# A change to a kernel

A Trainium2 kernel in raw Bass. Each change is traced through the code before it is run; then its result is given, and at the end why.

## The inputs

From the reference program:

~~~python
D_MODEL = 1024
BATCH = 1
SEQ = 1024
DEPTH = 2
DEC_BATCH = 8
DEC_SEQ = 16
PAST_LEN = 1024
CHUNK = 64
A_HEADS = 8
A_KV_HEADS = 2
A_GROUP = A_HEADS // A_KV_HEADS
HEAD_DIM = 64
A_Q = A_HEADS * HEAD_DIM
A_KV = A_KV_HEADS * HEAD_DIM
WINDOW = 128
WIN_CHUNKS = WINDOW // CHUNK
ROPE_DIM = HEAD_DIM // 4
ROPE_THETA = 500000.0
CONV_CH = D_MODEL // 2
CONV_W = 31
M_HEADS = 4
M_WIDTH = D_MODEL
M_DIM = M_WIDTH // M_HEADS
QK_CONV_W = 4
D_FF = 4 * D_MODEL
EVEN_IN = A_Q + 2 * A_KV + 2 * CONV_CH
EVEN_MIX = A_Q + CONV_CH
ODD_IN = 4 * M_WIDTH + 2 * M_HEADS
N_EVEN = (DEPTH + 1) // 2
N_ODD = DEPTH // 2
EPS = 1e-6
kernel_name = 'hybrid_streaming_swa_conformer_mlstm_step'
~~~

The reference program's inputs, by name, type and shape:

~~~text
x_prompt: float32 [1, 1024, 1024]
x_sample: float32 [8, 16, 1024]
cache_swa_k: float32 [1, 8, 128, 2, 64]
cache_swa_v: float32 [1, 8, 128, 2, 64]
state_conv: float32 [1, 8, 30, 512]
state_qk_conv: float32 [1, 8, 3, 2048]
state_mlstm_C: float32 [1, 8, 4, 256, 256]
state_mlstm_n: float32 [1, 8, 4, 256]
state_mlstm_m: float32 [1, 8, 4]
norm_mix_g: float32 [2, 1024]
norm_ffn_g: float32 [2, 1024]
norm_out_g: float32 [1024]
w_in_even: float32 [1, 1024, 1792]
attn_sink: float32 [1, 8]
conv_w: float32 [1, 31, 512]
conv_b: float32 [1, 512]
conv_ln_g: float32 [1, 512]
conv_ln_b: float32 [1, 512]
w_out_even: float32 [1, 1024, 1024]
w_in_odd: float32 [1, 1024, 4104]
qk_conv_w: float32 [1, 4, 2048]
qk_conv_b: float32 [1, 2048]
gate_b_i: float32 [1, 4]
gate_b_f: float32 [1, 4]
mlstm_norm_g: float32 [1, 1024]
w_out_odd: float32 [1, 1024, 1024]
w_ff1: float32 [2, 1024, 4096]
w_ff2: float32 [2, 4096, 1024]
~~~

## The kernel

This version passes the check below. Parts that the changes do not touch are left out, as marked.

~~~python
import concourse.bass as bass
from concourse import mybir
from contextlib import ExitStack
F32 = mybir.dt.float32
F32R = mybir.dt.float32r
ALU = mybir.AluOpType
ACT = mybir.ActivationFunctionType
AX = mybir.AxisListType.X
P = 128
D = 1024
KT = D // P
TP = 1024
NB, TB = 8, 16
T = TP + NB * TB
NT = 3
# ... lines 16 to 18 left out
CH = 64
NCH = TP // CH
HD = 64
WIN = 128
SK = WIN + TB
# ... lines 24 to 26 left out
CT = 4
# ... lines 28 to 39 left out
BURST = 4
# ... lines 41 to 43 left out
MD = 256
MA = MD + 1
# ... lines 46 to 48 left out
QH = QW - 1
# ... lines 50 to 73 left out
C_LB = C_LG + CT
C_SINK = C_LB + CT
C_SINKS = C_SINK + 4
# ... lines 77 to 81 left out
NCOL = C_MH + MH * 16
K_ID, K_ONE, K_PERM, K_CAUS, K_BLK = range(5)
# ... lines 84 to 95 left out
NSINK = 2
# ... lines 97 to 99 left out
def build(nc, t):
    es = ExitStack()
    with es:
        def sb(name, shape, dt=F32):
            return es.enter_context(nc.sbuf_tensor(name, shape, dt))
        def sem(name):
            return es.enter_context(nc.semaphore(name))
        cols = sb("cols", [P, NCOL])
# ... lines 108 to 112 left out
        a_hi = sb("a_hi", [P, KT, T], F32R)
        with nc.sbuf_tensor("a_lo", [P, KT, T], F32R) as a_lo:
# ... lines 115 to 118 left out
        mid = sb("mid", [P, 6784])
        with nc.sbuf_tensor("h_hi", [P, FK, T], F32R) as h_hi, nc.sbuf_tensor("h_lo", [P, FK, T], F32R) as h_lo:
            pass
        high = sb("high", [P, HIGH])
        psum = es.enter_context(nc.psum_tensor("psum", [P, 8, 512], F32))
        ident = mats[:, K_ID, :]
        ones = mats[:, K_ONE, :]
        x = low[:, 0:KT * T].rearrange("p (k t) -> p k t", k=KT)
        def carve(buf):
            at = [0]
            def take(*shape):
                n = 1
                for s in shape:
                    n *= s
                v = buf[:, at[0]:at[0] + n]
                at[0] += n
                if len(shape) == 2:
                    v = v.rearrange("p (a b) -> p a b", a=shape[0])
                if len(shape) == 3:
                    v = v.rearrange("p (a b c) -> p a b c", a=shape[0], b=shape[1])
                return v
            return take
        take = carve(mid)
# ... lines 142 to 144 left out
        take = carve(low)
# ... lines 146 to 148 left out
        take = carve(high)
        qT = take(4, T)
        kT = take(T)
        v128 = take(NCH, P)
        kc = take(NB, SK)
        take = carve(high)
        hst = take(CT, NB, HP)
        take = carve(high[:, T:])
        toep = take(RING, REACH, P)
        take = carve(high[:, 5 * T:])
        shifted = take(CT * NG, REACH * PH)
        taps_rev = take(CT, CW)
        same = take(GC)
        last_u = take(CT, HP)
        take = carve(mid)
        cos, sin, za, zs = take(T), take(T), take(T), take(T)
        vc = take(NB, P)
        v16 = take(NB, P)
        take = carve(mid)
        take(2, 4, CH)
# ... lines 169 to 178 stand in the diff
        take = carve(low)
        mq, mk, mo, mv = take(2, T), take(2, T), take(2, T), take(2, T)
        ks = take(MD)
        take = carve(high)
        vaug = take(NLC + 1, MA)
        qext = take(2, QEXT)
        qx = take(2, NB, P)
        cst = take(2, MA)
        csl = take(NCS, 2 * MA)
        kwm = sb("kwm", [P, 2, MD])
        qs = kwm.rearrange("p a b -> p (a b)").rearrange("p (a b c) -> p a b c", a=2, b=4)
        take = carve(high)
        gz, gt, glf, gb, gg, gd, gm, gp = [take(T) for _ in range(8)]
        take = carve(mid)
# ... lines 193 to 212 left out
        cols_in, mats_in, cs_tab_in, cache_in, hist_in = [sem(n) for n in (
            "cols_in", "mats_in", "cos_sin_in", "cache_in", "hist_in")]
        x_in = [sem(f"x_in{k}") for k in range(KT)]
        w_in = [sem(f"w_in{s}") for s in range(2)]
        split_step, w_high, w_split = sem("split_step"), sem("w_high"), sem("w_split")
        block_done, evicted = sem("block_done"), sem("evicted")
        a_free = sem("activations_read")
        sq_done, ssq_done = sem("sq_done"), sem("ssq_done")
        aux_done, aux_read, rsum_done, rbc_done = [sem(n) for n in ("aux_done", "aux_read", "rsum_done", "rbc_done")]
        hi_done, lo_done, hsq_done, h_done = [sem(n) for n in ("hi_done", "lo_done", "hsq_done", "h_done")]
        pads, sig_done, u_done, rope_done, kc_done, kv_out = [sem(n) for n in (
            "pads", "sig_done", "u_done", "rope_done", "kc_done", "kv_out")]
        taps_turned, taps_out, taps_in, hist_set, state_set = [sem(n) for n in (
            "taps_turned", "taps_out", "taps_in", "hist_set", "state_set")]
        toep_done, conv_sum, conv_read, bias_done = [sem(n) for n in (
            "toep_done", "conv_sum", "conv_read", "bias_done")]
        u_in = [sem(f"u_in{j}") for j in range(CT)]
        conv_in = [sem(f"conv_in{j}") for j in range(CT)]
# ... lines 231 to 240 stand in the diff
        qh_in = [sem(f"m_hist_in{i}") for i in range(4)]
        qh_out = [sem(f"m_hist_out{i}") for i in range(4)]
        es_done, e_done, st_done, intra_done, kw_done, ab_done, tb_done, num_done, c_done, cu_done, dn_done, ss_done, \
            sc_own, sc_done, hn_done, ht_done, mix_done = [sem("m_" + n) for n in (
                "scores", "decay", "gated", "intra", "kw", "numer", "inter_scaled", "num", "delta", "state", "den",
                "ss", "pow", "scale", "hn", "hT", "mix")]
        cs_in = [sem(f"m_cs_in{s}") for s in range(NCS)]
        cs_out = [sem(f"m_cs_out{s}") for s in range(NCS)]
        qx_done, kwm_done, csc_done, csu_done, cp_out, mix_out = [sem("m_" + n) for n in (
            "qx", "kwm", "sample_delta", "sample_state", "prompt_out", "mix_out")]
        gact_own = sem("gates_act_own")
        mneg_out, mneg_in, masked = sem("mneg_out"), sem("mneg_in"), sem("mneg_masked")
        v_turned, v_copied, qss_done = sem("v_turned"), sem("v_copied"), sem("qss_done")
        vc_in, v_old_out, act_step = sem("cached_values_in"), sem("v_old_out"), sem("act_step")
        piece_done, piece_out = sem("piece_done"), sem("piece_out")
        back_high, back_split = sem("back_high"), sem("back_split")
        mix_back = [sem(f"mix_back{h}") for h in range(MH)]
        y_done, y_pool, y_scaled, y_out = sem("y_done"), sem("y_pool"), sem("y_scaled"), sem("y_out")
        block = es.enter_context(nc.Block())
        AX_R0, AX_KROPE, AX_Q0 = 0, 3, 6
        AX_LN = AX_Q0 + NT
        AX_Q1, AX_Q2 = AX_LN + NT, AX_LN + 2 * NT
        AX_SQ = AX_Q2 + NT
        AX_Q3 = AX_SQ + NT
        AX_R1 = AX_Q3 + NT
        AX_R2 = AX_R1 + NT
        AX_GT = AX_R2 + NT
        AX_WC = AX_GT + 3
        AX_R3 = AX_WC + 1
        AX_R4 = AX_R3 + NT
        UNITS = 2 * NCH + NB
        def earlier(c, p, k):
            p_ = (p - k) % 2
            d = (p_ - p + k) // 2
            if isinstance(c, int) and not 0 <= 2 * (c - d) + p_ < UNITS:
                return None
            return (c - d if d else c), p_
        def first_two(n):
# ... lines 279 to 300 stand in the diff
        def by3(v):
            return v.rearrange("p (a b) -> p a b", a=NT)
        def gain(m, k):
            return cols[:, C_G + KT * m + k:C_G + KT * m + k + 1]
        def tok(i):
            return slice(i * TN, (i + 1) * TN)
        def conv_tok(i, j=None):
            v = ud[:, :, :, MN * i:MN * (i + 1)]
            return v if j is None else v[:, j]
# ... lines 310 to 313 left out
        def sample(v, pre, width):
            return v.rearrange("p (b w) -> p b w", w=width)[:, :, pre:pre + TB]
        @block.sync
        def _(sp):
            def load(u, s, split):
                if split is not None:
                    sp.wait_ge(w_split, split)
                sp.dma_start(w_raw[:, s, :], t["wall"][IN_ORDER[u] if isinstance(u, int) and u < U_OUT0 else u])\
# ... lines 322 to 336 left out
            with sp.Fori(U_OUT0 // 2, N_UNITS // 2) as i:
# ... lines 338 to 341 left out
        def _(pool):
            def split(s, loads, units, used):
# ... lines 344 to 350 left out
                nc.gpsimd.tensor_tensor(w_lo[:, s, :], w_raw[:, s, :], w_hi[:, s, :].bitcast(F32), ALU.subtract)\
# ... lines 352 to 354 left out
            def ff(u0, b0):
                before = [-1, 0] + FF_BLOCKS[:6]
                with pool.Fori(0, FC) as c:
# ... lines 358 to 360 left out
            def build(n):
# ... lines 362 to 366 left out
                nc.gpsimd.tensor_tensor(
                    toep[:, n % RING, :, :].rearrange("p a (c f) -> p a c f", f=PH),
                    shifted[:, n, :].rearrange("p (a f) -> p a f", f=PH).unsqueeze(2).to_broadcast(full),
                    same.unsqueeze(1).unsqueeze(3).to_broadcast(full), ALU.mult).then_inc(toep_done, 1)
# ... lines 371 to 373 left out
            taps = cols[:, C_CW:C_CB].rearrange("p (j r) -> p j r", j=CT)
# ... lines 375 to 377 left out
            pool.dma_start(vc[:, :, :], t["vcache"]).then_inc(vc_in, 16)
            for u in range(2, U_OUT0):
# ... lines 380 to 383 left out
                        build(n)
                if u == 2:
                    pool.wait_ge(vc_in, 16)
                    pool.dma_start(t["v_old"], vc[TB:WIN, :, :]).then_inc(v_old_out, 16)
            def scaled(i):
                pool.wait_ge(ln_rstd, i + 1)
                nc.gpsimd.tensor_tensor(
                    conv_tok(i), conv_tok(i),
                    by_phase(zs[:, tok(i)]).unsqueeze(1).to_broadcast([P, CT, PH, MN]), ALU.mult).then_inc(ln_scaled, 1)
# ... lines 393 to 398 stand in the diff
                for s in range(2):
                    split(s, i + 1, 2 * i + (s + 1), 2 * i + (s - 1))
            ff(U_FF0, B_FF0)
            single(U_GATE, B_GATE - 2)
            single(U_HEAD, B_GATE)
            single(U_HEAD + 1, B_GATE + 1)
            pool.wait_ge(cols_in, 16)
            for j in (2, 3):
                single(U_HEAD + j, B_HEAD + j - 1)
            def head(h, last):
# ... lines 409 to 415 left out
                nc.gpsimd.tensor_tensor(prompt, prompt, mats[:, K_CAUS, :].unsqueeze(1).to_broadcast([P, NLC, LC]),
                                        ALU.add)
                nc.gpsimd.tensor_tensor(mneg[:, TP:T], mneg[:, TP:T], mats[:, K_BLK, :], ALU.add).then_inc(masked, 1)
                for p in range(NLC + 1):
                    s = p % 2
                    pool.wait_ge(ss_done, 9 * h + (p + 1))
                    nc.gpsimd.tensor_tensor(sm[:, s, 4:5], sm[:, s, 3:4], cols[:, C_POW:C_POW + 1], ALU.add)\
                        .then_inc(sc_own, 1)
                    pool.wait_ge(sc_own, 18 * h + (2 * p + 1))
                    nc.gpsimd.tensor_tensor(sm[:, s, 5:6], sm[:, s, 4:5], cols[:, C_POW + 1:C_POW + 2], ALU.pow)\
# ... lines 426 to 429 left out
                    if last and p > LAST_O:
                        k = p - LAST_O - 1
                        pool.wait_ge(mix_back[k // 2], 16)
                        nc.gpsimd.tensor_scalar(a_hi[:, k, :], back[:, k, :], 1.0, 1.0, ALU.mult, ALU.mult)\
                            .then_inc(back_high, 1)
                        pool.wait_ge(back_high, k + 1)
                        nc.gpsimd.tensor_tensor(a_lo[:, k, :], back[:, k, :], a_hi[:, k, :].bitcast(F32),
                                                ALU.subtract).then_inc(back_split, 1)
# ... lines 438 to 441 left out
            with pool.Fori(0, MH - 1) as h:
                head(h, False)
            head(MH - 1, True)
            with pool.Fori(0, 3) as i:
# ... lines 446 to 453 left out
        def _(pe):
            mm = nc.tensor.matmul
            tr = nc.tensor.transpose
            def passes(s, k, kk, b, hi, lo, first, last, low_ready=None):
                z = 3 * (b % 2)
                n = 0
                order = ((w_hi, hi), (w_hi, lo), (w_lo, hi))
                for w, a in order if low_ready is None else (order[0], order[2], order[1]):
                    if low_ready is not None and n == 2:
                        low_ready()
                    for i in range(NT):
                        r = mm(psum[:, z + i, 0:TN], w[:, s, k * P:(k + 1) * P], a[:, kk, tok(i)],
# ... lines 466 to 468 left out
            def unit(s, units, b, free, ready=None, last_use=False):
# ... lines 470 to 472 left out
                for k in range(KT):
                    if ready is not None:
                        ready(k)
                    r = passes(s, k, k, b, a_hi, a_lo, k == 0, k == KT - 1)
# ... lines 477 to 479 left out
            def aux(n, cells, done=True):
# ... lines 481 to 533 left out
            def conv(n):
                j, g = divmod(n, NG)
                bank, at = 6 + n % BURST // 2, 256 * (n % 2)
# ... lines 537 to 543 left out
                for a in range(REACH):
                    r = mm(psum[:, bank, at:at + YCOL], toep[:, n % RING, REACH - 1 - a, :], uy[:, j % 2, g, a:a + YCOL],
                           start=a == 0, stop=a == REACH - 1)
                r.then_inc(conv_sum, 1)
            def rope(n, i, b, src):
                pe.wait_ge(evicted, b + 1)
                aux(n + i, [(0, TN, (mats[:, K_PERM, :], src[:, tok(i)], True, True))])
# ... lines 551 to 557 left out
            def beside(u):
# ... lines 559 to 563 left out
                def ready(k):
                    if u == 11 and k == 1:
                        pe.wait_ge(conv_read, CT * NG // 2)
                    if k in turns:
                        n, i = turns[k]
                        j = (AX_Q0, AX_Q1, AX_Q2, AX_Q3).index(n) if n != AX_KROPE else None
                        rope(n, i, IN_K if j is None else IN_Q + j, kT if j is None else qT[:, j, :])
                return ready
            for u in range(2, U_OUT0):
# ... lines 573 to 577 left out
                for i in range(NT):
# ... lines 579 to 582 left out
            def flip_v(g):
# ... lines 584 to 586 left out
                for i in range(4):
                    n, at = (P, CH * (4 * g + i)) if g < 4 else (TB, TP + TB * (4 * g - 16 + i))
                    r = tr(psum[0:n, 3 + 2 * (g % 2), P * i:P * i + P], vT[:, at:at + n], ident)
                r.then_inc(v_turned, 1)
            def key_blocks(c):
                if isinstance(c, int) and c < 2:
                    return [(0, CH * (c + 1), 0, 0)]
                return [(0, P, 0, c - 2), (1, CH, P, c)]
            def scores(c, p):
                n = 2 * c + p
                if not first_two(n):
                    pe.wait_ge(p_done, n - 1)
                if is_sample(c):
                    b = n - 2 * NCH
# ... lines 601 to 604 left out
                    for v in range(2):
                        h_ = slice(HD * v, HD * v + HD)
                        r = mm(psum[h_, p, 0:SK], qss[h_, b, :], kc[h_, b, :], start=True, stop=True)
                else:
                    pe.wait_ge(q_staged, n + 1)
                    w = CH * (c + 1) if isinstance(c, int) and c < 2 else 3 * CH
                    for v in range(2):
                        r = mm(psum[:, p, 192 * v:192 * v + w], qs[:, v, 2 * p:2 * p + 2, :],
                               kT[:, bass.ds(CH * c - (w - CH), w)], start=True, stop=True)
# ... lines 614 to 620 stand in the diff
                    pe.wait_ge(ptb_done, min(n - 5, 2 * NCH - 4) if isinstance(n, int) else n - 5)
                pe.sem_inc(pe_step, 1)
                if is_sample(c):
                    tr(psum[:, 2 + 2 * p, 0:P], pr[:, p, 0:P], ident)
                    r = tr(psum[0:TB, 2 + 2 * p, P:2 * P], pr[:, p, P:SK], ident)
                else:
                    for v in range(2):
                        for g, w, k0, _ in key_blocks(c):
                            r = tr(psum[0:w, 2 + 2 * p + g, P * v:P * v + P], pr[:, p, 192 * v + k0:192 * v + k0 + w],
                                   ident)
                r.then_inc(t_done, 1)
            def weigh(c, p):
                n = 2 * c + p
                pe.wait_ge(pt_done, n + 1)
                if isinstance(n, int) and n == 0:
                    pe.wait_ge(v_copied, 1)
                if not (isinstance(c, int) and (c < 2 or c >= NCH)):
                    pe.wait_ge(ptb_done, n - 3)
                if not first_two(n):
                    pe.wait_ge(mixed, n - 1)
                pe.sem_inc(pe_step, 1)
                if is_sample(c):
# ... lines 643 to 662 stand in the diff
                if isinstance(c, int):
                    for g in V_STEPS.get(2 * c + p, ()):
                        flip_v(g)
                    if 2 * c + p == 5:
                        pe.wait_ge(v_copied, 6)
            pe.wait_ge(evicted, IN_V)
            pe.wait_ge(aux_read, AX_R1)
            attention_steps(pe, step)
            pe.wait_ge(mixed, 2 * NCH + NB)
            def normed_conv(k):
                if k == CT:
                    pe.wait_ge(ln_lo, NT)
            for j in range(2):
                unit(j, U_OUT0 + j + 1, j, B_OUT0 + j - 1, None if j else normed_conv)
            with pe.Fori(1, 3) as i:
# ... lines 678 to 692 left out
            def head(h, last):
                def turn(n, src):
                    if n >= 2:
                        pe.wait_ge(vcp, 10 * h + (n - 1))
                    for j in range(2):
                        r = tr(psum[:, 6 + n % 2, P * j:P * j + P], src(j), ident)
# ... lines 699 to 718 left out
                def piece(m):
# ... lines 720 to 729 left out
                    for k in range(KT):
                        for q, (w, a) in enumerate(((w_hi, a_hi), (w_hi, a_lo), (w_lo, a_hi))):
                            r = mm(psum[:, PIECE_BANK, 0:TN], w[:, s, k * P:(k + 1) * P], a[:, k, tok(i)],
                                   start=k == 0 and q == 0, stop=k == KT - 1 and q == 2)
                    r.then_inc(piece_done if i < 2 else block_done, 1)
                def scores(p):
# ... lines 736 to 739 left out
                    q = slice(LC * c, LC * (c + 1))
                    for k in range(2):
                        r = mm(psum[:, s, P:2 * P], mk[:, k, q], mq[:, k, q], start=k == 0, stop=k == 1)
                    if c < NLC:
                        for k in range(2):
                            r = tr(psum[:, s, 2 * P + P * k:3 * P + P * k], mk[:, k, q], ident)
# ... lines 746 to 833 left out
        def _(dve):
# ... lines 835 to 837 left out
            def rest(m, k, n, src=None, g=None):
                dve.wait_ge(hi_done, n)
                src = x[:, k, :] if src is None else src
# ... lines 841 to 843 left out
            def add_squares(m, k):
# ... lines 845 to 849 left out
                else:
                    dve.wait_ge(ssq_done, n)
                    V.tensor_tensor(ssq[:, :], ssq[:, :], q, ALU.add).then_inc(ssq_done, 1)
            def token_scale(n, m):
# ... lines 854 to 857 left out
                dve.wait_ge(aux_read, n + NT)
                V.reciprocal(rbc[:, :], rbc[:, :]).then_inc(rsum_done, 1)
# ... lines 860 to 863 left out
            def residual(b, count, k, x_ready=None):
# ... lines 865 to 867 left out
                V.tensor_tensor(by3(x[:, k, :]), out3(b), by3(x[:, k, :]), ALU.add).then_inc(evicted, 1)
            def ff(b0, m, last):
                hb = FK * FC * (b0 > B_GATE)
                def up(c, j):
# ... lines 872 to 876 left out
                    V.tensor_tensor(h_lo[:, j, :], hid, h_hi[:, j, :].bitcast(F32), ALU.subtract).then_inc(h_done, 1)
                with dve.Fori(0, FC - 1) as c:
# ... lines 879 to 893 left out
            V.tensor_reduce(same, ident.rearrange("p (c f) -> p c f", f=PH), AX, ALU.add).then_inc(pads, 1)
# ... lines 895 to 911 left out
            def rope(n, dst, tile):
                for i in range(NT):
# ... lines 914 to 916 left out
                    V.tensor_tensor(dst[:, tok(i)], dst[:, tok(i)], cos[:, tok(i)], ALU.mult).then_inc(rope_done, 1)
                    dve.wait_ge(aux_read, n + i + 1)
                    dve.wait_ge(rope_done, 2 * (NT * tile + i) + 1)
                    V.tensor_tensor(dst[:, tok(i)], dst[:, tok(i)], za[:, tok(i)], ALU.add).then_inc(rope_done, 1)
            rows_v = zs[:, :]
            def centre(i):
                dve.wait_ge(aux_done, AX_LN + i + 1)
                for j in range(CT):
                    r = V.scalar_tensor_tensor(out=conv_tok(i, j), in0=by_phase(psum[:, 6 + (AX_LN + i) % 2, 0:TN]),
                                               scalar=-1.0 / (CT * P), in1=conv_tok(i, j),
                                               op0=ALU.mult, op1=ALU.add)
                r.then_inc(aux_read, 1)
            def variance(i):
                n = AX_SQ + i
                dve.wait_ge(aux_done, n + 1)
                V.tensor_scalar(rows_v[:, tok(i)], psum[:, 6 + n % 2, 0:TN], 1.0 / (CT * P), EPS,
                                ALU.mult, ALU.add).then_inc(aux_read, 1)
                dve.wait_ge(aux_read, n + 1)
                V.reciprocal(rows_v[:, tok(i)], rows_v[:, tok(i)]).then_inc(ln_v, 1)
            for j in range(CT):
                glu(j)
            project(IN_K, kT)
            for j in range(CT):
                dve.wait_ge(conv_out[j], 32)
# ... lines 941 to 947 stand in the diff
            rope(AX_Q0, qT[:, 0, :], 1)
            dve.wait_ge(cache_in, 16)
            dve.wait_ge(rope_done, 2 * NT)
            V.tensor_copy(kc[:, :, WIN:SK], sample(kT[:, TP:T], 0, TB)).then_inc(kc_done, 1)
            project(IN_Q + 2, qT[:, 2, :])
            for i in range(NT):
                centre(i)
            rope(AX_Q1, qT[:, 1, :], 2)
            rope(AX_Q2, qT[:, 2, :], 3)
            project(IN_Q + 3, qT[:, 3, :])
            for i in range(NT):
                variance(i)
            rope(AX_Q3, qT[:, 3, :], 4)
            def copy_v(g):
                dve.wait_ge(v_turned, g + 1)
                n, dst = (P, v128[:, 4 * g:4 * g + 4, :]) if g < 4 else (TB, v16[0:TB, 4 * g - 16:4 * g - 12, :])
                V.tensor_copy(dst, psum[0:n, 3 + 2 * (g % 2), :].rearrange("p (a b) -> p a b", a=4)).then_inc(v_copied, 1)
            def conv_low(i):
# ... lines 966 to 980 stand in the diff
                if is_sample(c):
                    src = psum[:, p, 0:SK].unsqueeze(1)
                else:
                    w = CH * (c + 1) if isinstance(c, int) and c < 2 else 3 * CH
                    src = psum[:, p, 0:384].rearrange("p (v k) -> p v k", v=2)[:, :, 0:w]
                dve.wait_ge(s_done, n + 1)
                if not first_two(n):
                    dve.wait_ge(p_done, n - 1)
                V.tensor_reduce(st[:, p, 0:width], src, AX, ALU.max).then_inc(stat_done, 1)
# ... lines 990 to 1026 stand in the diff
                n = 2 * c + p
                dve.wait_ge(t_done, n + 1)
                dve.wait_ge(pv_done, n - 1)
# ... lines 1030 to 1039 stand in the diff
                    if n == 0:
                        project(IN_V, vT)
# ... lines 1042 to 1055 stand in the diff
                add_squares(1, k)
            for k in range(KT):
                if k == KT - 1:
                    residual(B_OUT0 + k, B_OUT0 + k + 1, k, 32)
                rest(1, k, KT + k + 1)
            add_squares(1, KT - 1)
            token_scale(AX_R1, 1)
            ff(B_FF0, 2, False)
            token_scale(AX_R2, 2)
# ... lines 1065 to 1072 left out
            R4 = slice(0, MH)
# ... lines 1074 to 1082 left out
            row(V.tensor_scalar(gt[0:64, :], gz[0:64, :], cols[0:64, C_GB:C_GB + 1], None, ALU.add))
            row(V.tensor_scalar(gm[32:36, :], gt[32:36, :], 0.0, None, ALU.min))
            dve.wait_ge(gates_act, 1)
            row(V.tensor_tensor(glf[R4, :], gm[32:36, :], gz[32:36, :], ALU.subtract))
            first_values(0)
            row(V.tensor_tensor_scan(gb[R4, :], gp[R4, :], glf[R4, :], 0.0, ALU.mult, ALU.add))
            row(V.tensor_tensor(gg[R4, :], gt[R4, :], gb[R4, :], ALU.subtract))
            row(V.tensor_copy(gz[R4, :], gg[R4, :]))
            m0 = cols[R4, C_M0:C_M0 + NB]
# ... lines 1092 to 1094 left out
            row(V.tensor_tensor_scan(gm[R4, :], gd[R4, :], gz[R4, :], 0.0, ALU.add, ALU.max))
            V.tensor_tensor(mend[R4, 0:8], gb[R4, LC - 1:TP:LC], gm[R4, LC - 1:TP:LC], ALU.add)
            row(V.tensor_tensor(mend[R4, 8:16], gb[R4, TP + TB - 1:T:TB], gm[R4, TP + TB - 1:T:TB], ALU.add))
            first_values(1)
            row(V.memset(gp[R4, 0:LC], 0.0))
            row(V.tensor_copy(gp[R4, LC:TP].rearrange("p (c t) -> p c t", t=LC),
                              mend[R4, 0:7].unsqueeze(2).to_broadcast([MH, NLC - 1, LC])))
            row(V.tensor_copy(gp[R4, TP:T].rearrange("p (c t) -> p c t", t=TB),
                              m0.unsqueeze(2).to_broadcast([MH, NB, TB])))
            row(V.tensor_copy(gd[R4, 0:TP].rearrange("p (c t) -> p c t", t=LC),
                              gm[R4, LC - 1:TP:LC].unsqueeze(2).to_broadcast([MH, NLC, LC])))
            row(V.tensor_copy(gd[R4, TP:T].rearrange("p (c t) -> p c t", t=TB),
                              gm[R4, TP + TB - 1:T:TB].unsqueeze(2).to_broadcast([MH, NB, TB])))
            V.tensor_scalar(mneg[R4, :], gm[R4, :], -1.0, None, ALU.mult)
            V.tensor_tensor(rows[0:4, :], gp[R4, :], gm[R4, :], ALU.subtract)
            V.tensor_tensor(rows[32:36, :], gg[R4, :], gd[R4, :], ALU.subtract)
            V.tensor_copy(rows[64:68, :], gg[R4, :])
            V.scalar_tensor_tensor(out=rows[96:100, :], in0=gb[R4, :], scalar=-1.0, in1=gm[R4, :],
                                   op0=ALU.mult, op1=ALU.subtract)
            V.tensor_tensor(wc16[R4, 0:8], gp[R4, 0:TP:LC], gd[R4, 0:TP:LC], ALU.subtract)
            row(V.tensor_tensor(wc16[R4, 8:16], gp[R4, TP:T:TB], gd[R4, TP:T:TB], ALU.subtract))
            assert rowc[0] == GATE_TO_EXP
            dve.wait_ge(gates_act, 4)
            row(V.tensor_tensor(wd[R4, :].rearrange("p (h i) -> p h i", h=MH), wc16[R4, :].unsqueeze(1).to_broadcast([MH, MH, 16]),
                                cols[R4, C_MH:C_MH + MH * 16].rearrange("p (h i) -> p h i", h=MH), ALU.mult))
# ... lines 1120 to 1134 left out
            def head(h, last):
                dve.wait_ge(mix_done, 9 * h + ONE)
                V.tensor_scalar(rth[:, :, :], rtc[:, :, :, bass.ds(h, 1)].rearrange("p c q o -> p c (q o)"),
# ... lines 1138 to 1145 left out
                def qk_ext(j):
# ... lines 1147 to 1161 left out
                    for r in range(QW):
                        w = head_par[:, H_W + QW * i + r:H_W + QW * i + r + 1]
                        for part, (o, a) in enumerate((
# ... lines 1165 to 1169 left out
                            else:
                                dve.wait_ge(qconv, 32 * h + (8 * i + 2 * r + part - 1))
# ... lines 1172 to 1203 left out
                def numerator(p):
# ... lines 1205 to 1207 left out
                    V.tensor_tensor(num[:, s, 0:MA], psum[:, 2, 0:MA], tB[:, s, 0:MA], ALU.add).then_inc(num_done, 1)
                    dve.wait_ge(num_done, 9 * h + (p + 1))
                    den = num[:, s, MD:MA]
# ... lines 1211 to 1216 left out
                    V.reciprocal(sm[:, s, 2:3], sm[:, s, 1:2]).then_inc(dn_done, 1)
                def normed(p):
# ... lines 1219 to 1232 left out
                def updated(b):
# ... lines 1234 to 1236 left out
                    V.scalar_tensor_tensor(out=m, in0=m, scalar=wch[:, 8 + b:9 + b], in1=psum[:, 4:6, 0:MA],
                                           op0=ALU.mult, op1=ALU.add).then_inc(csu_done, 1)
                gated(0)
                for p in range(NLC + 1):
# ... lines 1241 to 1244 left out
                    if c < NLC:
                        dve.wait_ge(c_done, 8 * h + (c + 1))
                        V.scalar_tensor_tensor(out=cst[:, :, :], in0=cst[:, :, :], scalar=wch[:, c:c + 1],
                                               in1=psum[:, 4:6, 0:MA], op0=ALU.mult, op1=ALU.add).then_inc(cu_done, 1)
# ... lines 1249 to 1279 left out
        def _(act):
            A = nc.scalar.activation
            dma = act.dma_start
            def high_part(m, k, src=None):
                src = x[:, k, :] if src is None else src
                A(a_hi[:, k, :], src, ACT.Copy, scale=1.0 if m is None else gain(m, k)).then_inc(hi_done, 1)
            def square(m, k):
# ... lines 1287 to 1289 left out
                A((sq, hid)[k % 2], x[:, k, :], ACT.Square).then_inc(sq_done, 1)
            def root(m):
                act.wait_ge(rsum_done, m + 1)
                A(rbc[:, :], rbc[:, :], ACT.Sqrt).then_inc(rbc_done, 1)
            def ff(b0, m, last):
                hb = FK * FC * (b0 > B_GATE)
                def up(c, j):
                    act.wait_ge(evicted, 12 * c + (b0 + j + 1))
                    A(h_hi[:, j, :], hid, ACT.Square)
                    A(hid, hid, ACT.Square).then_inc(hsq_done, 1)
# ... lines 1300 to 1309 left out
            dma(cols[:, :], t["cols"]).then_inc(cols_in, 16)
# ... lines 1311 to 1330 left out
            for j in range(CT):
                A(blocks(ud[:, j, :, :])[:, :, :, 0:REACH - 1], hst[:, j, :, :].rearrange("p b (a s) -> p s b a", s=PH),
                  ACT.Copy).then_inc(hist_set, 1)
            def spread(j):
                act.wait_ge(evicted, 2 * j + 2)
                A(zs, zs, ACT.Sigmoid).then_inc(sig_done, 1)
# ... lines 1337 to 1344 left out
                A(last_u[:, j, :].rearrange("p (m s) -> p s m", s=PH), u[:, :, PCOL - HP // PH:PCOL], ACT.Copy)
                A(hst[:, j, :, :].rearrange("p b (a s) -> p s b a", s=PH), blocks(u)[:, :, :, SCOL - HP // PH:SCOL],
                  ACT.Copy).then_inc(state_set, 1)
# ... lines 1348 to 1350 left out
            def gather(b):
                for m in range(BURST // 2 * b, BURST // 2 * (b + 1)):
                    j, g = divmod(2 * m, NG)
                    act.wait_ge(conv_sum, 2 * m + 2)
                    src = psum[:, 6 + m % 2, :].rearrange("p (h n) -> p h n", h=2)
                    dst = uy[:, j % 2, g:g + 2, 0:NM]
                    A(dst[:, :, 0:TP // PH], src[:, :, 0:TP // PH], ACT.Copy)
                    A(dst[:, :, TP // PH:NM].rearrange("p h (b w) -> p h b w", b=NB),
                      src[:, :, PCOL:UCOL].rearrange("p h (b w) -> p h b w", w=SCOL)[:, :, :, 0:TB // PH],
                      ACT.Copy).then_inc(conv_read, 1)
# ... lines 1361 to 1364 left out
            def conv_bias(j):
                act.wait_ge(conv_in[j], 16 * NG)
                A(ud[:, j, :, 0:NM], ud[:, j, :, 0:NM], ACT.Identity, bias=cols[:, C_CB + j:C_CB + j + 1])\
# ... lines 1368 to 1383 left out
            dma(t["k_s"], kc[:, :, TB:SK]).then_inc(kv_out, 16)
            for n in range(CT * NT):
# ... lines 1386 to 1389 left out
                A(by_phase(lnsq[:, n % SQ_SLOTS, :]), conv_tok(i, j), ACT.Square).then_inc(ln_sq, 1)
            for i in range(NT):
                act.wait_ge(ln_v, i + 1)
                A(zs[:, tok(i)], zs[:, tok(i)], ACT.Sqrt).then_inc(ln_rstd, 1)
            for i in range(NT):
                act.wait_ge(ln_scaled, i + 1)
                for j in range(CT):
                    A(conv_tok(i, j), conv_tok(i, j), ACT.Silu, bias=cols[:, C_LB + j:C_LB + j + 1],
                      scale=cols[:, C_LG + j:C_LG + j + 1]).then_inc(ln_y, 1)
            def probs(c, p):
                n = 2 * c + p
# ... lines 1401 to 1407 stand in the diff
                    w = CH * (c + 1) if isinstance(c, int) and c < 2 else 3 * CH
                    cells = [(v, 192 * v, w) for v in range(2)]
# ... lines 1410 to 1419 stand in the diff
                if not first_two(n):
                    act.wait_ge(pv_done, n - 1)
                if is_sample(c):
                    A(pT[:, p, 0, :], psum[:, 2 + 2 * p, 0:P], ACT.Copy)
                    r = A(pT[0:TB, p, 1, :], psum[0:TB, 2 + 2 * p, P:2 * P], ACT.Copy)
                else:
                    w = CH if isinstance(c, int) and c == 0 else P
                    r = A(pT[0:w, p, 0:2, :], psum[0:w, 2 + 2 * p, 0:2 * P].rearrange("p (v q) -> p v q", v=2), ACT.Copy)
# ... lines 1428 to 1445 stand in the diff
                i = 2 * c + p - 2 * NCH - 1 if isinstance(c, int) else -1
                if i in (0, 2, 4):
                    conv_high(i // 2)
                if i == 1:
                    act.wait_ge(evicted, IN_V + 1)
                    dma(t["v_p"], vT[:, TP - WIN:TP]).then_inc(kv_out, 16)
                    dma(t["v_s"], vT[:, TP:T]).then_inc(kv_out, 16)
            attention_steps(act, step)
            act.wait_ge(ln_lo, NT)
# ... lines 1455 to 1474 left out
            A(gz[32:36, :], gt[32:36, :], ACT.Abs).then_inc(gact_own, 1)
            act.wait_ge(gact_own, 1)
            A(gz[32:36, :], gz[32:36, :], ACT.Exp, scale=-1.0).then_inc(gact_own, 1)
            act.wait_ge(gact_own, 2)
            A(gz[32:36, :], gz[32:36, :], ACT.Ln, bias=1.0).then_inc(gates_act, 1)
            act.wait_ge(gate_rows, GATE_TO_EXP)
            for q in (0, 32, 96):
                r = A(rows[q:q + MH, :], rows[q:q + MH, :], ACT.Exp)
                if q:
                    r.then_inc(gates_act, 1)
            A(wc16[0:MH, :], wc16[0:MH, :], ACT.Exp).then_inc(gates_act, 1)
# ... lines 1486 to 1489 left out
            def head(h, last):
# ... lines 1491 to 1503 left out
                dma(mneg[:, :], mneg_dram[h].unsqueeze(0).to_broadcast([P, T])).then_inc(mneg_in, 16)
                for b in range(NCS):
                    sample_in(b)
                def turned(n, dst):
                    act.wait_ge(vtr, 10 * h + (n + 1))
                    A(dst, psum[:, 6 + n % 2, 0:MD], ACT.Copy).then_inc(vcp, 1)
# ... lines 1510 to 1516 left out
                def silu(i):
                    act.wait_ge(qconv, 32 * h + 8 * (i + 1))
                    dst = mk[:, i, :] if i < 2 else mq[:, i - 2, :]
                    A(dst, dst, ACT.Silu).then_inc(qsilu, 1)
# ... lines 1521 to 1537 left out
                A(mo[:, 0, :], mo[:, 0, :], ACT.Sigmoid).then_inc(osig, 1)
# ... lines 1539 to 1566 left out
                def masked_keys(b):
                    if b >= 2:
                        act.wait_ge(csc_done, 8 * h + (b - 1))
                    A(kwm[:, b % 2, :], ks, ACT.Copy, scale=ws8[:, b:b + 1]).then_inc(kwm_done, 1)
# ... lines 1571 to 1574 left out
                def ogate(m):
# ... lines 1576 to 1579 left out
                    A(mo[:, 1, tok(m)], mo[:, 1, tok(m)], ACT.Sigmoid).then_inc(osig, 1)
# ... lines 1581 to 1640 left out
            for i in range(POOL_Y):
                k = KT - POOL_Y + i
                act.wait_ge(y_pool, i + 1)
                A(x[:, k, :], x[:, k, :], ACT.Copy, scale=gain(4, k)).then_inc(y_scaled, 1)
# ... lines 1645 to 1655 left out
def _lay_out(i):
# ... lines 1657 to 1692 left out
    sink = i["attn_sink"][0]
# ... lines 1694 to 1712 left out
    at = np.arange(P)
# ... lines 1714 to 1745 left out
def _put_back(r):
# ... lines 1747 to 1760 left out
    qs = from_heads(r["qk_s"]).reshape(1, NB, QH, 2 * D)
# ... lines 1762 to 1785 left out
~~~

## The check

Each version is built for the chip and then run in the instruction-level simulator with its race detector on. The run must end, and the outputs must be finite and agree with the reference within bounds. A version can fail by a data race, a semaphore race, a deadlock, NaN or inf, wrong values, a read of memory that it has not written, or a refusal by the build. The simulator fills memory that was never written with NaN and refuses most reads of bytes that still belong to an earlier tile.

## Change 1, to the kernel above

~~~diff
--- before.py
+++ after.py
@@ -169,10 +169,9 @@
         qss = take(NB, 4 * TB)
         pr = take(2, 2 * 192)
         pT = take(2, 4, P)
-        ob = take(2, P)
-        obs = take(2, P)
         st = take(2, 16)
         nsink = mid[:, 4 * T + 2 * NB * P:4 * T + 2 * NB * P + 5]
+        halves = mid[:, 4 * T + 2 * NB * P + 5:4 * T + 2 * NB * P + 7]
         lnsq = uy.rearrange("p a g n -> p (a g n)")[:, 0:SQ_SLOTS * TN].rearrange("p (a b) -> p a b", a=SQ_SLOTS)
         taps_dram = nc.dram_tensor("taps_dram", [GC, CT, NG, CW], F32).ap()
         mneg_dram = nc.dram_tensor("mneg_dram", [MH, T], F32).ap()
@@ -231,10 +230,10 @@
         conv_out = [sem(f"conv_state_out{j}") for j in range(CT)]
         ln_sq, ln_v, ln_rstd, ln_scaled, ln_y, ln_hi, ln_lo = [sem("ln_" + n) for n in (
             "sq", "var", "rstd", "scaled", "y", "hi", "lo")]
-        q_staged, s_done, stat_done, m_done, p_done, t_done, pt_done, ptb_done, pe_step, pv_done, den_done, o_done, ot_done, \
-            ahi_done, mixed = [sem("att_" + n) for n in (
-                "staged", "scores", "stat", "max", "probs", "tr", "tr_copied", "tr_last_copied", "step", "pv", "den", "out", "out_tr",
-                "hi", "mixed")]
+        q_staged, s_done, stat_done, m_done, sink_moved, p_done, den_done, rec_done, norm_done, t_done, pt_done, ptb_done, \
+            pe_step, pv_done, ahi_done, mixed = [sem("att_" + n) for n in (
+                "staged", "scores", "stat", "max", "sink", "probs", "den", "reciprocal", "normed", "tr", "tr_copied",
+                "tr_last_copied", "step", "pv", "hi", "mixed")]
         spilled, gates_act, gate_rows, g_out = sem("spilled"), sem("gates_act"), sem("gate_rows"), sem("gate_out")
         par_in, head_set, qconv, qsilu, osig, vtr, vcp = [sem("m_" + n) for n in (
             "par_in", "head_set", "conv", "silu", "ogate", "vtr", "vcopied")]
@@ -279,22 +278,18 @@
             return isinstance(n, int) and n < 2
         def is_sample(c):
             return isinstance(c, int) and c >= NCH
-        def result_places(c, p):
+        def result_place(c, p):
             if is_sample(c):
                 b = 2 * (c - NCH) + p
                 at = slice(TP + TB * b, TP + TB * (b + 1))
-                return [(h_, slice(0, 4), at, psum[h_, 6 + p, P + h_.start:P + h_.stop].rearrange(
-                    "p (j q) -> p j q", j=4)) for h_ in (slice(0, HD), slice(HD, P))]
-            return [(slice(0, P), slice(2 * p, 2 * p + 2), bass.ds(CH * c, CH),
-                     psum[:, 6 + p, P:2 * P].rearrange("p (j q) -> p j q", j=2))]
+                return slice(0, 4), at, psum[:, 6 + p, 0:HD].rearrange("p (j q) -> p j q", j=4)
+            return (slice(2 * p, 2 * p + 2), bass.ds(CH * c, CH),
+                    psum[:, 6 + p, 0:P].rearrange("p (j q) -> p j q", j=2))
         def attention_steps(engine, step):
-            for n in range(6):
+            for n in range(UNITS + 4):
                 step(n // 2, n % 2)
-            with engine.Fori(3, NCH) as c:
-                step(c, 0)
-                step(c, 1)
-            for n in range(2 * NCH, UNITS + 3):
-                step(n // 2, n % 2)
+        def key_width(c):
+            return CH * (c + 1) if isinstance(c, int) and c < 2 else 3 * CH
         def out3(b):
             s = 3 * (b % 2)
             return psum[:, s:s + 3, 0:TN]
@@ -393,6 +388,38 @@
             single(U_OUT0, U_OUT0 - 1)
             for i in range(NT):
                 scaled(i)
+            def stage(c, p):
+                n = 2 * c + p
+                if not first_two(n):
+                    pool.wait_ge(s_done, n - 1)
+                for v in range(2):
+                    r = nc.gpsimd.tensor_scalar(qs[:, v, 2 * p:2 * p + 2, :], qT[:, 2 * p:2 * p + 2, bass.ds(CH * c, CH)],
+                                                halves[:, v:v + 1], 1.0, ALU.mult, ALU.mult)
+                r.then_inc(q_staged, 1)
+            def sink_less_max(c, p):
+                n = 2 * c + p
+                width, col = (1, C_SINKS) if is_sample(c) else (2, C_SINK + 2 * p)
+                pool.wait_ge(m_done, n + 1)
+                if not first_two(n):
+                    pool.wait_ge(p_done, n - 1)
+                nc.gpsimd.tensor_tensor(st[:, p, 4:4 + width], st[:, p, 2:2 + width], cols[:, col:col + width], ALU.add)\
+                    .then_inc(sink_moved, 1)
+            def denominators(c, p):
+                n, width = 2 * c + p, 1 if is_sample(c) else 2
+                pool.wait_ge(p_done, n + 1)
+                if not first_two(n):
+                    pool.wait_ge(norm_done, n - 1)
+                nc.gpsimd.tensor_tensor(st[:, p, 8:8 + width], st[:, p, 6:6 + width], st[:, p, 10:10 + width], ALU.add)\
+                    .then_inc(den_done, 1)
+            def step(c, p):
+                for k, part in ((-1, stage), (0, sink_less_max), (0, denominators)):
+                    u = earlier(c, p, k)
+                    if u and not (k == -1 and is_sample(u[0])):
+                        part(*u)
+            pool.wait_ge(rope_done, 2 * NT * 5)
+            pool.wait_ge(stat_done, NSINK)
+            stage(0, 0)
+            attention_steps(pool, step)
             single(U_OUT0 + 1, U_OUT0)
             pool.wait_ge(v_old_out, 16)
             with pool.Fori(U_OUT0 // 2 + 1, U_FF0 // 2) as i:
@@ -614,7 +641,7 @@
                 r.then_inc(s_done, 1)
             def flip(c, p):
                 n = 2 * c + p
-                pe.wait_ge(p_done, n + 1)
+                pe.wait_ge(norm_done, n + 1)
                 if not first_two(n):
                     pe.wait_ge(pt_done, n - 1)
                 if not (isinstance(n, int) and n < 6):
@@ -643,20 +670,18 @@
                     b = n - 2 * NCH
                     for v in range(2):
                         h_ = slice(HD * v, HD * v + HD)
-                        mm(psum[h_, 6 + p, 0:HD], pT[:, p, 0, h_], vc[:, b, h_], start=True, stop=False)
-                        r = mm(psum[h_, 6 + p, 0:HD], pT[0:TB, p, 1, h_], v16[0:TB, b, h_], start=False, stop=True)
+                        mm(psum[h_, 6 + p, 0:HD], vc[:, b, h_], pT[:, p, 0, h_], start=True, stop=False)
+                        r = mm(psum[h_, 6 + p, 0:HD], v16[0:TB, b, h_], pT[0:TB, p, 1, h_], start=False, stop=True)
                 else:
                     parts = key_blocks(c)
-                    for v in range(2):
-                        for g, w, _, tile in parts:
-                            r = mm(psum[:, 6 + p, HD * v:HD * v + HD], pT[0:w, p, 2 * g + v, :],
-                                   v128[0:w, tile, HD * v:HD * v + HD], start=g == 0, stop=g == len(parts) - 1)
+                    for g, w, _, tile in parts:
+                        for v in range(2):
+                            h_ = slice(HD * v, HD * v + HD)
+                            r = mm(psum[h_, 6 + p, 0:P], v128[0:w, tile, h_], pT[0:w, p, 2 * g + v, :],
+                                   start=g == 0, stop=g == len(parts) - 1)
                 r.then_inc(pv_done, 1)
-            def flip_out(c, p):
-                pe.wait_ge(o_done, 2 * c + p + 1)
-                tr(psum[:, 6 + p, P:2 * P], (obs if is_sample(c) else ob)[:, p, :], ident).then_inc(ot_done, 1)
             def step(c, p):
-                for k, stage in ((0, scores), (3, flip_out), (2, weigh), (1, flip)):
+                for k, stage in ((0, scores), (2, flip), (3, weigh)):
                     u = earlier(c, p, k)
                     if u:
                         stage(*u)
@@ -941,7 +966,9 @@
             project(IN_Q, qT[:, 0, :])
             dve.wait_ge(conv_sum, CT * NG)
             project(IN_Q + 1, qT[:, 1, :])
-            V.memset(qs[:, :, :, :], 0.0).then_inc(stat_done, 1)
+            V.memset(halves, 0.0)
+            V.memset(halves[0:HD, 0:1], 1.0)
+            V.memset(halves[HD:P, 1:2], 1.0).then_inc(stat_done, 1)
             V.tensor_scalar(nsink, cols[:, C_SINK:C_SINK + 5], -1.0, None, ALU.mult).then_inc(stat_done, 1)
             dve.wait_ge(cs_tab_in, 32)
             rope(AX_KROPE, kT, 0)
@@ -966,15 +993,6 @@
                 dve.wait_ge(ln_hi, i + 1)
                 hi, lo = [v[:, CT:2 * CT, tok(i)].rearrange("p j (m f) -> p j f m", f=PH) for v in (a_hi, a_lo)]
                 V.tensor_tensor(lo, conv_tok(i), hi.bitcast(F32), ALU.subtract).then_inc(ln_lo, 1)
-            def stage(c, p):
-                n = 2 * c + p
-                if not first_two(n):
-                    dve.wait_ge(s_done, n - 1)
-                for v in range(2):
-                    h_ = slice(HD * v, HD * v + HD)
-                    r = V.tensor_scalar(qs[h_, v, 2 * p:2 * p + 2, :], qT[h_, 2 * p:2 * p + 2, bass.ds(CH * c, CH)],
-                                        1.0, None, ALU.mult)
-                r.then_inc(q_staged, 1)
             def maxima(c, p):
                 n = 2 * c + p
                 width, col = (1, 4) if is_sample(c) else (2, 2 * p)
@@ -990,37 +1008,21 @@
                 dve.wait_ge(stat_done, n + (NSINK + 1))
                 V.scalar_tensor_tensor(out=st[:, p, 2:2 + width], in0=st[:, p, 0:width], scalar=-ATT_SCALE,
                                        in1=nsink[:, col:col + width], op0=ALU.mult, op1=ALU.min).then_inc(m_done, 1)
-            def denominators(c, p):
+            def normalise(c, p):
                 n, width = 2 * c + p, 1 if is_sample(c) else 2
-                dve.wait_ge(p_done, n + 1)
-                V.tensor_tensor(st[:, p, 8:8 + width], st[:, p, 6:6 + width], st[:, p, 10:10 + width], ALU.add)\
-                    .then_inc(den_done, 1)
-                dve.wait_ge(den_done, 2 * n + 1)
-                if not first_two(n):
-                    dve.wait_ge(o_done, n - 1)
-                V.reciprocal(st[:, p, 12:12 + width], st[:, p, 8:8 + width]).then_inc(den_done, 1)
-            def output(c, p):
-                n = 2 * c + p
-                dve.wait_ge(pv_done, n + 1)
-                dve.wait_ge(den_done, 2 * n + 2)
-                if not first_two(n):
-                    dve.wait_ge(ot_done, n - 1)
-                if is_sample(c):
-                    for v in range(2):
-                        h_ = slice(HD * v, HD * v + HD)
-                        r = V.tensor_scalar(obs[h_, p, h_], psum[h_, 6 + p, 0:HD], st[h_, p, 12:13], None, ALU.mult)
-                else:
-                    r = V.tensor_tensor(ob[:, p, :].rearrange("p (v d) -> p v d", v=2),
-                                        psum[:, 6 + p, 0:P].rearrange("p (v d) -> p v d", v=2),
-                                        st[:, p, 12:14].unsqueeze(2).to_broadcast([P, 2, HD]), ALU.mult)
-                r.then_inc(o_done, 1)
+                dve.wait_ge(den_done, n + 1)
+                V.reciprocal(st[:, p, 12:12 + width], st[:, p, 8:8 + width]).then_inc(rec_done, 1)
+                dve.wait_ge(rec_done, n + 1)
+                w = SK if is_sample(c) else key_width(c)
+                for v in range(width):
+                    a = pr[:, p, 192 * v:192 * v + w]
+                    r = V.tensor_scalar(a, a, st[:, p, 12 + v:13 + v], None, ALU.mult)
+                r.then_inc(norm_done, 1)
             def mixed_in(c, p):
                 n = 2 * c + p
-                places = result_places(c, p)
+                k, at, src = result_place(c, p)
                 dve.wait_ge(ahi_done, n + 1)
-                for h_, k, at, src in places:
-                    r = V.tensor_tensor(a_lo[h_, k, at], src, a_hi[h_, k, at].bitcast(F32), ALU.subtract)
-                r.then_inc(mixed, 1)
+                V.tensor_tensor(a_lo[:, k, at], src, a_hi[:, k, at].bitcast(F32), ALU.subtract).then_inc(mixed, 1)
             def copy_last(c, p):
                 if isinstance(c, int) and (c < 2 or c >= NCH):
                     return
@@ -1030,10 +1032,9 @@
                 V.tensor_scalar(pT[0:CH, p, 2:4, :], psum[0:CH, 3 + 2 * p, 0:2 * P].rearrange("p (v q) -> p v q", v=2),
                                 1.0, None, ALU.mult).then_inc(ptb_done, 1)
             def step(c, p):
-                for k, part in ((0, maxima), (-1, stage), (1, denominators), (3, mixed_in), (2, output),
-                                (1, copy_last)):
+                for k, part in ((0, maxima), (1, normalise), (2, copy_last), (4, mixed_in)):
                     u = earlier(c, p, k)
-                    if u and not (k == -1 and is_sample(u[0])):
+                    if u:
                         part(*u)
                 if isinstance(c, int):
                     n = 2 * c + p
@@ -1042,14 +1043,11 @@
                     for g in V_STEPS.get(n, ()):
                         copy_v(g)
                     if n == 5:
-                        V.memset(obs[:, :, :], 0.0)
                         V.tensor_copy(qss.rearrange("p b (j t) -> p b j t", j=4),
                                       qT[:, :, TP:T].rearrange("p j (b t) -> p b j t", t=TB)).then_inc(qss_done, 1)
                     if n - 2 * NCH - 2 in (0, 2, 4):
                         conv_low((n - 2 * NCH - 2) // 2)
-            dve.wait_ge(rope_done, 2 * NT * 5)
             dve.wait_ge(stat_done, NSINK)
-            stage(0, 0)
             attention_steps(dve, step)
             for k in range(KT - 1):
                 residual(B_OUT0 + k, B_OUT0 + k + 1, k, 32)
@@ -1401,7 +1399,7 @@
                 act.wait_ge(m_done, n + 1)
                 if not first_two(n):
                     act.wait_ge(t_done, n - 1)
-                    act.wait_ge(den_done, 2 * n - 2)
+                    act.wait_ge(den_done, n - 1)
                 if is_sample(c):
                     cells = [(0, 0, SK)]
                 else:
@@ -1410,10 +1408,8 @@
                 for v, a, w in cells:
                     A(pr[:, p, a:a + w], psum[:, p, a:a + w], ACT.Exp, bias=st[:, p, 2 + v:3 + v], scale=ATT_SCALE,
                       accum_out=st[:, p, 6 + v:7 + v])
-                col = C_SINK + (4 if is_sample(c) else 2 * p)
-                for v, _, _ in cells:
-                    r = A(st[:, p, 10 + v:11 + v], cols[:, col + v:col + v + 1], ACT.Exp, bias=st[:, p, 2 + v:3 + v])
-                r.then_inc(p_done, 1)
+                act.wait_ge(sink_moved, n + 1)
+                A(st[:, p, 10:10 + len(cells)], st[:, p, 4:4 + len(cells)], ACT.Exp).then_inc(p_done, 1)
             def copy_first(c, p):
                 n = 2 * c + p
                 act.wait_ge(t_done, n + 1)
@@ -1428,18 +1424,17 @@
                 r.then_inc(pt_done, 1)
             def result_high(c, p):
                 n = 2 * c + p
-                act.wait_ge(ot_done, n + 1)
+                act.wait_ge(pv_done, n + 1)
                 act.sem_inc(act_step, 1)
-                for h_, k, at, src in result_places(c, p):
-                    r = A(a_hi[h_, k, at], src, ACT.Copy)
-                r.then_inc(ahi_done, 1)
+                k, at, src = result_place(c, p)
+                A(a_hi[:, k, at], src, ACT.Copy).then_inc(ahi_done, 1)
             def conv_high(i):
                 act.wait_ge(ln_y, CT * NT)
                 act.wait_ge(block_done, B_OUT0)
                 A(a_hi[:, CT:2 * CT, tok(i)].rearrange("p j (m f) -> p j f m", f=PH), conv_tok(i), ACT.Copy)\
                     .then_inc(ln_hi, 1)
             def step(c, p):
-                for k, part in ((3, result_high), (0, probs), (1, copy_first)):
+                for k, part in ((2, copy_first), (4, result_high), (0, probs)):
                     u = earlier(c, p, k)
                     if u:
                         part(*u)
~~~

### Trace

**Step 1. Hunks.**
- Carve: `ob`, `obs` go, `st` moves down, `halves` is two columns of `mid`.
- Semaphores: `o_done`, `ot_done` go; `sink_moved`, `rec_done`, `norm_done` come; `den_done` counts once per unit.
- `result_place` reads bank 6+p from column 0; `attention_steps` is unrolled over UNITS+4; `key_width` is new.
- Pool: `stage`, `sink_less_max`, `denominators`, before `single(U_OUT0 + 1, ...)`.
- PE: `flip` waits `norm_done`; `weigh` swaps operands; `flip_out` goes; lags are 0, 2, 3.
- DVE: memsets of `halves`; `normalise` replaces `output`; lags 0, 1, 2, 4; the `obs` memset and the `rope_done` wait go.
- ACT: `probs` waits `den_done, n - 1` and `sink_moved`; `result_high` waits `pv_done`; lags 2, 4, 0.

**Step 2. Space.** In `mid`, `take(2, 4, CH)` is 0:512, `qss` 512:1024, `pr` 1024:1792, `pT` 1792:2816, `st` 2816:2848. The old `st` was at 3328:3360. Both lie in `za` (2304:3456). Does a rope access still touch it? `maxima(0)` waits `s_done`, which follows `scores(0)`, which waits `q_staged`, which follows Pool's `wait_ge(rope_done, 2 * NT * 5)` = 30, the total of five ropes. That chain also replaces the DVE wait that was removed, including for `qss` reading `qT` at n=5. `halves` is 6661:6663, past `nsink` 6656:6661 and inside 6784. The first `mid` carve (142 to 144) is left out.

**Step 3. `halves`.** Three memsets run on DVE: all zero, then two ones on partitions 0:64 and 64:128, and only the last increments `stat_done`. Is the overlap of writes a race? All three are writes on one in-order engine. The Trainium skill warns about a read after a write on this engine and says the next held operation starts after the pipe drains; for write after write with no wait it does not say. The readers on Pool wait `stat_done >= 2`, behind all three. This remains a small doubt about the detector, with no shown failure. The count before `maxima` is still two, so `n + (NSINK + 1)` is right.

**Step 4. `stage` on Pool.** It writes `qs[:, v, 2p:2p+2, :]` on all 128 partitions, so the dropped zero memset is not needed: the half with factor 0 becomes zero from finite `qT`. Both operands are in SBUF. The `[P, 1]` scalar is fp32. Reuse waits `s_done, n - 1`, meaning scores of n-2 has read the slot. Samples are skipped by `is_sample(u[0])`: at n=31, `earlier` with k=-1 gives (16, 0), skipped.

**Step 5. Statistics.** Columns: max 0:2, negated max 2:4, shifted sink 4:6, sums 6:8, sink exponent 10:12, denominator 8:10, reciprocal 12:14.
- Column 4: `sink_less_max` waits `p_done, n - 1`, so probs(n-2) has read it.
- Column 2: rewritten by `maxima(n)` after its wait on `p_done, n - 1`; probs(n-2) waited `sink_moved, n - 1` first, so Pool's read is done too.
- Columns 6 and 10: probs waits `den_done, n - 1`.
- Column 8: `denominators` waits `norm_done, n - 1`.
- Column 12: reciprocal waits `den_done, n + 1`, which carries that same `norm_done` order.
- Reciprocal to `normalise` is a read after write on DVE; `dve.wait_ge(rec_done, n + 1)` stands between.

Values: exp(sink + negated max) equals the old exp with bias. For samples, `C_SINKS = C_SINK + 4` matches the old column. The read of `cols` on Pool follows `m_done`, hence DVE's reading of `cols` into `nsink`.

**Step 6. Scaling of `pr`.** Rows of `pr` are queries, so one reciprocal per row and per v is the same division moved before the values. n=0: w=64; n=2: w=128; n=4: w=192; sample: 144, width 1, rows v*64 + j*16 + t. The input and output are identical addresses, so no partial overlap. `accum_out` took the sum beforehand. ACT rewrites the slot after `t_done, n - 1`; PE reads it after `norm_done, n + 1`.

**Step 7. `weigh`.** For a prompt, lhsT is `v128[0:w, tile, h_]` (w by 64), rhs is `pT[0:w, p, 2g+v, :]` (w by 128), output 64 by 128 on `psum[h_, 6 + p, 0:P]`. Columns are (j q), partitions (v d), exactly what `result_place` reads. The samples give 64 by 64, columns (j t), read with j=4.

Now g is the outer loop: start v=0, start v=1, stop v=0, stop v=1 in one bank. Does the second start clear the first group's bits? The Trainium skill's PSUM page says the zero region is the bank times the quadrants written; v=0 writes quadrants 0 and 1, v=1 writes 2 and 3. The groups are independent, so the sum over g survives.

**Step 8. Bank orders.** Bank 6+p: `weigh(n)` waits `mixed, n - 1`; ACT reads after `pv_done, n + 1`; DVE after `ahi_done, n + 1`. Readers never overlap. Banks 2+2p: `pt_done, n - 1`. Banks 3 and 5: `ptb_done, n - 5` is copy_last(n-2), with the cap at 28 right for n=31 (26) through n=33 (28). `flip_v` also uses 3 and 5; through step 5 the latest flip is flip(3), with one key block, on banks 2 and 4 only. flip(4) comes at step 6, behind `wait_ge(v_copied, 6)`. flip(1) writes bank 4 only after `normalise(1)`, which follows DVE's `project(IN_V, vT)` at n=0.

**Step 9. Deadlock by hand.** Step 0: Pool has stage(0); PE scores(0); Pool stage(1), needing no `s_done`; DVE maxima(0); Pool sink(0); ACT probs(0); Pool denominators(0). Step 1: scores(1), maxima(1), normalise(0). Step 2: PE flip(0), ACT copy_first(0). Step 3: weigh(0), needing `v_copied` 1; `V_STEPS` is left out, but the old weigh(0) stood one step earlier. Step 4: ACT result_high(0), DVE mixed_in(0).

Middle, n=20: scores(20) needs p_done 19 (ACT step 18) and q_staged 21 (Pool step 19). flip(18) needs normalise(18), DVE step 19, whose denominators are Pool step 18. weigh(17) needs copy_first(17) and copy_last(17), both step 19, and mixed_in(15), step 19. ACT probs(20) needs flip(18), PE step 20, issued after scores(20), which needs probs(18) and stage(20). Result_high(16) needs weigh(16), PE step 19. No edge points forward.

Last: weigh(39) at n=42, result_high(39) and mixed_in(39) at n=43, the last of 44. PE's final `mixed` 40 is met.

**Step 10. Pool's delayed split.** `single(U_OUT0 + 1, U_OUT0)` now follows attention. PE consumes that slot in the unit with j=1, after attention, and no attention step waits on `w_split`. Before attention, `single(U_OUT0, ...)` and `scaled` keep their places, and ACT's `conv_high` at n=33 depends on them.

**Step 11. Weighing.** No certain fault is found. Semaphores grow by one. The remaining doubts are the overlapping DVE memsets, the pointer scalar with an immediate on Pool, and interleaved groups in one bank. The riskiest new access is `normalise` writing `pr` in place between ACT and PE, closed by `pe.wait_ge(norm_done, n + 1)` and `act.wait_ge(t_done, n - 1)`. The forecast is that the version should pass; if it fails, a detector complaint about the memsets is the likeliest form.

Verdict before the run: it passes the check (chance of passing: 77 in 100).

### Result

The version failed with a data race.

~~~text
RaceCondition: Single-core race (core 0)
WRITE(mid) without proper synchronization with prior op WRITE(mid) which is DVE instruction #44, but this WRITE is only synchronized with DVE instructions through #41.
Prior Instruction I-9232 : DVE Memset out=[dt.float32@mid_set+6661:[[6784, 128], [1, 2]]] mode=Const constant=0 
Current Instruction I-9233 : DVE Memset out=[dt.float32@mid_set+6661:[[6784, 64], [1, 1]]] mode=Const constant=1065353216 
~~~

## Trying a fix

The message sets two writes of `mid` against each other. The prior one, I-9232, is DVE instruction #44: `V.memset(halves, 0.0)`, columns 6661 and 6662 on 128 partitions. The current one, I-9233, is `V.memset(halves[0:HD, 0:1], 1.0)`, column 6661 on 64 partitions, and it is ordered only behind DVE instructions through #41. The change put both lines in with no wait between them, so queue order alone separates two writes of the same cells. `V.memset(halves[HD:P, 1:2], 1.0)` overlaps the zeroing in column 6662 in the same way. A repair has to order the writes or make them disjoint. Another increment in `stat_done` for a wait would shift `NSINK` and the count in `maxima`. Four memsets of separate quarters need no wait. The paired writes in `stage` and `normalise` are already disjoint.

~~~diff
--- before.py
+++ after.py
@@ -967,5 +967,6 @@
             dve.wait_ge(conv_sum, CT * NG)
             project(IN_Q + 1, qT[:, 1, :])
-            V.memset(halves, 0.0)
+            V.memset(halves[HD:P, 0:1], 0.0)
+            V.memset(halves[0:HD, 1:2], 0.0)
             V.memset(halves[0:HD, 0:1], 1.0)
             V.memset(halves[HD:P, 1:2], 1.0).then_inc(stat_done, 1)
~~~

Each cell of `halves` is now written once, so neither one meets an earlier zero. The last memset still carries the single `stat_done` increment, behind the other three on DVE, and Pool waits for both increments before `stage`. No count or space total moves. The remaining risk is a second fault that the early stop hid: the new Pool statistics, the in-place scaling of `pr` or the swapped products. Their waits recount as closed, so a pass is likely. Chance of passing: 80 in 100.

The patched version passed the check.

The run confirms that the race is gone and that no second fault stood behind it in the simulator; the patched version was not run on a chip. The patch cures the fault: the four rectangles are disjoint, so there is no pair left to order. It gives up one fill for two smaller ones and keeps the rest of the change. Another place would be a wait on a separate semaphore after the zero fill, which would leave `NSINK` alone.

## Why change 1 failed

The message shows the deciding rule: the checker does not take program order on DVE as ordering two overlapping writes. Before the change, the zero fill of `qs` counted in `stat_done`, and DVE waited with `dve.wait_ge(stat_done, NSINK)` before `stage(0, 0)` wrote over it.

Whether a chip would be harmed is unclear. The Trainium skill's VectorE page says both that the next operation does not start until the pipe empties and that one which is not held starts earlier.

The trace in hindsight. Step 3 reached the right place and then let it go. It saw the overlap of the three memsets and passed on with "a small doubt about the detector, with no shown failure", although it had found no order for the two writes beyond "one in-order engine". The printed code shows elsewhere that same-engine dependencies are waited for: `dve.wait_ge(rec_done, n + 1)` before `normalise` uses the reciprocal, and `dve.wait_ge(rope_done, 2 * (NT * tile + i) + 1)` before a second write to `dst`. The waits on `stat_done` by the readers order the reads and leave the writes as they were.

Step 3 also did not ask whether the second memset is held. By that page's model it is not: it has no input, its output starts in the same quadrant as the zero fill, and the zero fill has no pointer scalar that would hold the next instruction. Step 11 named the memsets as the likeliest failure yet forecast a pass.

To carry over. When a change writes part of SBUF more than once on DVE, as with a whole-tile memset followed by partial memsets, compare the written rectangles; where two overlap with no wait or explicit drain between them, expect this checker to report a write-write race.
